# A change to a kernel

A Trainium2 kernel in Tile. Each change is traced through the code before it is run; then its result is given, and at the end why.

## The inputs

From the reference program:

~~~python
D_MODEL = 1024
BATCH = 1
SEQ = 512
DEPTH = 1
D_BRANCH = 512
N_BRANCHES = 3
EPS = 1e-6
GMLP_CHUNK = 128
GMLP_GROUPS = 4
GMLP_GDIM = D_BRANCH // GMLP_GROUPS
GLA_HEADS = 4
GLA_DK = D_BRANCH // 2 // GLA_HEADS
GLA_DV = D_BRANCH // GLA_HEADS
GLA_GATE_RANK = 16
GLA_GATE_TAU = 16.0
GLA_CHUNK = 64
DSA_HEADS = 4
DSA_HDIM = D_BRANCH // DSA_HEADS
DSA_IDX_HEADS = 4
DSA_IDX_DIM = 64
DSA_QBLOCK = 128
DSA_TOPK_MAX = 256
N_BUCKETS = 32
MAX_DISTANCE = 128
N_GROUPS = 4
EXPERTS_PER_GROUP = 4
N_EXPERTS = N_GROUPS * EXPERTS_PER_GROUP
D_EXPERT = 256
TOPK_IN_GROUP = 2
IN_SIZES = (
    D_BRANCH, D_BRANCH,
    GLA_HEADS * GLA_DK, GLA_HEADS * GLA_DK,
    GLA_HEADS * GLA_DV, GLA_HEADS * GLA_DV,
    GLA_GATE_RANK,
    DSA_HEADS * DSA_HDIM, DSA_HEADS * DSA_HDIM, DSA_HEADS * DSA_HDIM,
    DSA_IDX_HEADS * DSA_IDX_DIM, DSA_IDX_DIM, DSA_IDX_HEADS,
    N_BRANCHES * D_MODEL,
)
N_IN = sum(IN_SIZES)
kernel_name = "hybrid_gmlp_gla_dsa_hier_moe"
~~~

The reference program's inputs, by name, type and shape:

~~~text
x: float32 [1, 512, 1024]
c: float32 [1, 1024]
w_mod: float32 [1, 1024, 6144]
b_mod: float32 [1, 6144]
g_norm1: float32 [1, 1024]
g_norm2: float32 [1, 1024]
w_in: float32 [1, 1024, 7508]
gmlp_ln_g: float32 [1, 512]
gmlp_ln_b: float32 [1, 512]
gmlp_w_s: float32 [1, 4, 128, 128]
gmlp_b_s: float32 [1, 4, 128]
gla_w_gate2: float32 [1, 16, 256]
gla_b_gate: float32 [1, 256]
gla_norm_g: float32 [1, 128]
dsa_qnorm_g: float32 [1, 128]
dsa_knorm_g: float32 [1, 128]
rel_bias: float32 [32, 4]
w_branch: float32 [1, 3, 512, 1024]
b_branch_gate: float32 [1, 3, 1024]
w_out: float32 [1, 1024, 1024]
w_group: float32 [1, 1024, 4]
b_group: float32 [1, 4]
w_router: float32 [1, 1024, 16]
b_router: float32 [1, 16]
w_exp_gate: float32 [1, 16, 1024, 256]
w_exp_up: float32 [1, 16, 1024, 256]
w_exp_down: float32 [1, 16, 256, 1024]
~~~

## The kernel

This version passes the check below. Parts that the changes do not touch are left out, as marked.

~~~python
import math
from contextlib import ExitStack
from types import SimpleNamespace
import numpy as np
import concourse.bass as bass
import concourse.tile as tile
from concourse import mybir
from concourse.bass import ds
from concourse._compat import with_exitstack
FT = mybir.dt.float32
FR = mybir.dt.float32r
I32 = mybir.dt.int32
AF = mybir.ActivationFunctionType
OP = mybir.AluOpType
AX = mybir.AxisListType
PSUM = bass.MemoryType.PSUM
DRAM = bass.MemoryType.DRAM
S = 512
D = 1024
NT = 4
EPS = 1e-6
TOPK = 128
NEG = -1e30
OFF = -3e38
TILES_T = (["sp", "iq0", "iq1"] + [f"gq{i}" for i in range(2)] + [f"gk{i}" for i in range(2)]
           + [f"au{i}" for i in range(4)] + [f"ga{i}" for i in range(24)])
COLS = {"au": 0, "av": 512, "gq": 1024, "gk": 1280, "gv": 1536, "gr": 2048, "lr": 2560, "dq": 2576,
        "dk": 3088, "dv": 3600, "iq": 4112, "ik": 4368, "iw": 4432, "ga": 4436}
TOK = [n + str(i) for n in ("gv", "gr", "av", "dq", "dk", "dv") for i in range(2)]
C_IOTA, C_TOK, C_KC, C_KT, C_KE, C_KO, C_LST = 0, 128, 132, 181, 229, 278, 327
C_END = 455
LV = [1, 2, 4, 8, 16, 32, 64]
def constants():
# ... lines 34 to 39 left out
        same = blk[:, None] == blk[None, :]
# ... lines 41 to 67 left out
    oh = (np.arange(32)[:, None] == bucket[::-1][None, :]).astype(np.float32)
    return np.eye(128, dtype=np.float32), c, neg, oh, tl
def lay_out(a):
    f = {k: np.ascontiguousarray(v) for k, v in a.items()}
# ... lines 72 to 98 left out
    o["w_mod"] = f["w_mod"][0]
    o["b_mod"] = f["b_mod"]
    o["g_norm2"] = f["g_norm2"]
    o["lnv"] = np.concatenate([f["gmlp_ln_g"], f["gmlp_ln_b"], f["gmlp_b_s"].reshape(1, 512)], 1)
    o["gnorm"] = f["gla_norm_g"]
    o["w_s"] = f["gmlp_w_s"][0]
    o["wg2"] = f["gla_w_gate2"][0]
    o["bg2"] = f["gla_b_gate"]
    o["rel"] = f["rel_bias"]
    o["w_branch"] = f["w_branch"][0]
    o["w_out"] = f["w_out"][0]
    o["wr"] = np.concatenate([f["w_group"][0], np.zeros((D, 7), np.float32), f["w_router"][0]], 1)
    o["br"] = np.concatenate([f["b_group"], np.full((1, 7), OFF, np.float32), f["b_router"]], 1)
    o["w_eg"] = f["w_exp_gate"][0]
    o["w_eu"] = f["w_exp_up"][0]
    o["w_ed"] = f["w_exp_down"][0]
    return o
PV_G1, PV_SH, PV_SC, PV_BG, PV_Q, PV_K, PV_C, PV_G2 = 0, 8, 16, 24, 48, 49, 50, 58
def bcast(ap, n, off=0, p=128):
    return bass.AP(tensor=ap.tensor, offset=ap.offset + off, ap=[[0, p], [1, n]])
class Weave:
    def __init__(self):
        self.q, self.t, self.n = [], 0, 0
    def start(self, gen, delay=0):
        self.q.append((self.t + delay, self.n, gen))
        self.n += 1
    def tick(self):
        due = sorted(e for e in self.q if e[0] <= self.t)
        self.q = [e for e in self.q if e[0] > self.t]
        for _, n, g in due:
            d = next(g, None)
            if d is not None:
                self.q.append((self.t + d, n, g))
        self.t += 1
    def drain(self):
        while self.q:
            self.tick()
@with_exitstack
def trunk(ctx: ExitStack, tc: tile.TileContext, I, out, dbg=None):
    nc = tc.nc
    dbg = dbg or {}
    def dump(name, ap):
        if name in dbg:
            nc.sync.dma_start(dbg[name], ap)
    V, A, G, T, SY = nc.vector, nc.scalar, nc.gpsimd, nc.tensor, nc.sync
    consts = ctx.enter_context(tc.tile_pool(name="consts", bufs=1))
    dram = ctx.enter_context(tc.tile_pool(name="dram", bufs=1, space=DRAM))
    pmm = ctx.enter_context(tc.tile_pool(name="pmm", bufs=3, space=PSUM))
    pms = ctx.enter_context(tc.tile_pool(name="pms", bufs=5, space=PSUM))
    sm = ctx.enter_context(tc.tile_pool(name="sm", bufs=2))
    ph1 = ExitStack()
    def pool(name, st=ph1, bufs=1, side="left"):
        return st.enter_context(tc.tile_pool(name=name, bufs=bufs, side=side, reuse_waits="tile"))
    bt_ = pool("bt_", ctx)
    bp = pool("bp")
    sp_ = pool("sp_", bufs=9)
    wps = ExitStack()
    mp = pool("mp", wps)
    ws = pool("ws", wps, bufs=4)
    hps = ExitStack()
    c1 = pool("c1", hps)
    hp = pool("hp", hps, side="right")
    ctx.enter_context(tc.manual_schedule())
    BUFS = {"Y": 2, "YB": 2, "MG": 2, "T1": 1, "T2": 1, "T3": 1, "E": 2}
    def bank(name="ms"):
        return (pmm if name == "mm" else pms).tile([128, 512], FT, name="bank_" + name)
    def sml(name="s"):
        return sp_.tile([128, 512], FT, name=name, tag="s")
    def big(tag, name, dt=FT, n=2048):
        return {"Y": bp, "YB": mp, "T1": mp, "T2": mp}.get(tag, bt_).tile([128, n], dt, name=name, tag=tag, bufs=BUFS[tag])
    def pair(tag, name):
        return [big(tag, name + x, FR).rearrange("p (k t) -> p k t", k=4) for x in "hl"]
    def mm3(o, l, r, first, last):
        for i, (a, b) in enumerate(((0, 0), (0, 1), (1, 0))):
            T.matmul(o, l[a], r[b], start=first and i == 0, stop=last and i == 2)
    def rsqrt(dst, src, scale, n):
        t = sm.tile([128, n], FT, name="rs_t", tag="rs_t", bufs=3)
        V.tensor_scalar(t, src, scale, EPS, OP.mult, OP.add)
        G.tensor_tensor(dst, t, mhalf[:, 0:n], OP.pow)
    def split(hi, lo, src, eng=None, scale=None):
        if scale is None:
            A.activation(hi, src, AF.Copy)
            (eng or V).tensor_tensor(lo, src, hi.bitcast(FT), OP.subtract)
        else:
            A.activation(hi, src, AF.Copy, scale=scale)
            V.scalar_tensor_tensor(lo, src, scale, hi.bitcast(FT), OP.mult, OP.subtract)
    ident = consts.tile([128, 128], FT, name="ident")
    pv = consts.tile([128, 66], FT, name="pv")
    A.dma_start(pv, I["pv"])
    A.dma_start(ident, I["id"])
    mhalf = consts.tile([128, 16], FT, name="mhalf")
    ones_c = consts.tile([128, 128], FT, name="ones_c")
    G.memset(mhalf, -0.5)
    G.memset(ones_c, 1.0)
    xt_ = [big("T3", "xa"), big("E", "xb")]
    xts = [xt_[ti // 2][:, (ti % 2) * 1024:(ti % 2) * 1024 + 1024] for ti in range(NT)]
    for ti in range(NT):
        SY.dma_start(xts[ti], I["x"][ti * 128:(ti + 1) * 128])
    wmr, first_raw = [], {}
    def load_mod(dc):
        t = big(("Y", "YB")[dc % 2], "wmod").rearrange("p (k h c) -> p k h c", k=8, h=2)
        a = I["w_mod"]
        for h in range(2):
            SY.dma_start(t[:, :, h, :], bass.AP(tensor=a.tensor, offset=a.offset + dc * 128 + 1024 * h,
                                                ap=[[8 * 6144, 128], [6144, 8], [1, 128]]))
        wmr.append(t)
    def load_unit(src, k):
        raw = ws.tile([128, 1024], FT, name="raw", bufs=3)
        SY.dma_start(raw.rearrange("p (k c) -> p k c", k=k), src)
        return raw
    def split_unit(raw, k, hl=None, eng=None):
        hi, lo = hl or (ws.tile([128, 1024], FR, name="whi"), ws.tile([128, 1024], FR, name="wlo"))
        split(hi, lo, raw, eng)
        return [t.rearrange("p (k c) -> p k c", k=k) for t in (hi, lo)]
    def first_load(i):
        first_raw[i] = load_unit(I["w_t"][i].rearrange("p (k c) -> p k c", k=8), 8)
    mgt = [big("MG", f"mg_{i}", FR) for i in range(2)]
    fu = {}
    def first_split(i):
        hl = None if i < 4 else [mgt[j][:, (i - 4) * 1024:(i - 3) * 1024] for j in range(2)]
        fu[i] = split_unit(first_raw[i], 8, hl, G)
    load_mod(0)
    first_load(0)
    load_mod(1)
    first_load(1)
    th = sm.tile([128, 8], FT, name="c_th")
    A.activation(th, pv[:, PV_C:PV_C + 8], AF.Tanh, scale=0.5)
    c_act = consts.tile([128, 8], FT, name="c_act")
    V.scalar_tensor_tensor(th, th, 1.0, pv[:, PV_C:PV_C + 8], OP.add, OP.mult)
    V.tensor_scalar(c_act, th, 0.5, None, OP.mult)
    bsc = consts.tile([128, 8], FT, name="bsc")
    V.tensor_scalar(bsc, pv[:, PV_SC:PV_SC + 8], 1.0, None, OP.add)
    bgh = consts.tile([128, 24], FT, name="bgh")
    V.tensor_scalar(bgh, pv[:, PV_BG:PV_BG + 24], 0.5, None, OP.mult)
    gqk = consts.tile([128, 1], FT, name="gqk")
    V.tensor_tensor(gqk, pv[:, PV_Q:PV_Q + 1], pv[:, PV_K:PV_K + 1], OP.mult)
    hT = [hp.tile([128, 8, 512], FR, name="hTh"), hp.tile([128, 8, 512], FR, name="hTl")]
    xnT = [big("T1", "xnT0").rearrange("p (k t) -> p k t", k=4), big("T2", "xnT1").rearrange("p (k t) -> p k t", k=4)]
    ss = sm.tile([128, 4], FT, name="ss", bufs=1)
    rstd = sm.tile([128, 4], FT, name="rstd1", bufs=1)
    for ti in range(NT):
        scr = big("E", "scr", n=1024)
        A.activation(scr, xts[ti], AF.Square, accum_out=ss[:, ti:ti + 1])
        rsqrt(rstd[:, ti:ti + 1], ss[:, ti:ti + 1], 1.0 / D, 1)
        V.tensor_scalar(xts[ti], xts[ti], rstd[:, ti:ti + 1], None, OP.mult)
    def x_t(dc):
        b = bank()
        for ti in range(NT):
            T.transpose(b[:, ti * 128:(ti + 1) * 128], xts[ti][:, dc * 128:(dc + 1) * 128], ident)
        def evac():
            if dc % 2 or dc > 3:
                A.activation(xnT[dc // 4][:, dc % 4], b, AF.Copy)
            else:
                V.tensor_copy(xnT[dc // 4][:, dc % 4], b)
        return evac
    mods_ = {}
    def mod_gemv(dc):
# ... lines 256 to 267 left out
    def mod_apply(dc):
        md = mods_.pop(dc)
        mc = sm.tile([128, 2], FT, name="mc", bufs=3)
        V.tensor_scalar(mc[:, 0:1], md[:, 0:1], pv[:, PV_SH + dc:PV_SH + dc + 1], None, OP.add)
        V.tensor_scalar(mc[:, 1:2], md[:, 1:2], bsc[:, dc:dc + 1], pv[:, PV_G1 + dc:PV_G1 + dc + 1], OP.add, OP.mult)
        hf = sml("hf")
        A.activation(hf, xnT[dc // 4][:, dc % 4], AF.Identity, bias=mc[:, 0:1], scale=mc[:, 1:2])
        split(hT[0][:, dc], hT[1][:, dc], hf)
    sb = {}
    def first_mm(i, dc):
        if i not in sb:
            sb[i] = bank("mm" if i < 3 else "ms")
        mm3(sb[i], [x[:, dc] for x in fu[i]], [x[:, dc] for x in hT], dc == 0, dc == 7)
    def first_c(dc):
        n = min(2 * (dc + 1), 6)
        for i in range(n):
            for d in (range(dc + 1) if i >= n - 2 and dc < 3 else (dc,)):
                first_mm(i, d)
    loads = [(load_mod, 2), (first_load, 2), (first_load, 3), (load_mod, 3), (first_load, 4), (first_load, 5), (load_mod, 4),
             (load_mod, 5), (load_mod, 6), (load_mod, 7)]
    for dc in range(9):
        for _ in range((3, 3, 2, 1, 1, 0, 0, 0, 0)[dc]):
# ... lines 290 to 294 left out
        if dc < 8:
            mod_gemv(dc)
        ev = [x_t(i) for i in {1: (3, 4), 2: (5,), 3: (6,), 4: (7,)}.get(dc, ())]
        if dc == 0:
            first_split(0)
# ... lines 300 to 308 left out
    TLr = c1.tile([128, 1280], FR, name="TLr")
    tl0 = big("E", "tl0")
    SY.dma_start(tl0, I["tl"])
    mk = c1.tile([128, 768], mybir.dt.uint8, name="mk")
    masks = [mk[:, 128 * i:128 * (i + 1)] for i in range(6)]
    neg0 = c1.tile([128, 128], FT, name="neg0")
# ... lines 315 to 319 left out
    gnb = c1.tile([128, 128], FT, name="gnb")
    SY.dma_start(gnb, bcast(I["gnorm"], 128))
    t5 = sml("t5")
    relt = sm.tile([32, 4], FT, name="relt", bufs=1)
    SY.dma_start(t5[0:32, :], I["t5"])
    SY.dma_start(relt, I["rel"])
    u_d = dram.tile([4, 640], FT, name="u_d")
    m_d = dram.tile([128, 4, 640], FT, name="m_d")
    mod_d = dram.tile([2, 1024], FT, name="mod_d")
    wv = Weave()
    R = SimpleNamespace()
    sc_t = [None]
    bg = []
    def fill(n):
        for _ in range(min(n, len(bg))):
            bg.pop(0)()
# ... lines 336 to 338 left out
    def add_units(lst):
        i0 = len(units)
        units.extend(lst)
        return list(range(i0, len(units)))
    def prefetch(upto_split, upto_load, maxs=1):
        while pos_["load"] < min(upto_load, len(units)) and pos_["load"] < pos_["split"] + 3:
            u = pos_["load"]
            uraw[u] = load_unit(*units[u][1:3])
            pos_["load"] += 1
        n = 0
        while pos_["split"] < min(upto_split, pos_["load"]) and n < maxs:
            u = pos_["split"]
            kind, src, k = units[u][:3]
# ... lines 352 to 357 left out
    def need(us):
        while us and pos_["split"] <= us[-1]:
            prefetch(us[-1] + 1, us[-1] + 3)
    rounds_per_tick = [1]
    def chunk(us, fn):
        need(us)
        wv.tick()
        fn()
        n, u = 0, us[-1] + 1
        while u < len(units) and n < 2:
            n += units[u][0] == "w"
            u += 1
        prefetch(u, u + 3)
        fill(rounds_per_tick[0])
    def job_t(name, evac):
        us = add_units([("w", I["w_t"][TILES_T.index(name)].rearrange("p (k c) -> p k c", k=8), 8)])
        def run():
            b = bank("mm")
            for hf in range(2):
                def go(hf=hf):
                    g = usplit[us[0]]
                    for kt in range(4 * hf, 4 * hf + 4):
                        mm3(b, [x[:, kt] for x in g], [x[:, kt] for x in hT], kt == 0, kt == 7)
                chunk(us, go)
            evac(b)
        jobs.append(run)
    def job_m(name, evac):
        i = 2 * TOK.index(name)
        us = add_units([("w", I["w_m"][i + q].rearrange("p (k c) -> p k c", k=4), 4) for q in range(2)])
        def run():
            for j in range(2):
                b = bank("mm")
                for t in range(2):
                    def go(t=t):
                        g = [usplit[u] for u in us]
                        ti = 2 * j + t
                        for kt in range(8):
                            mm3(b[:, t * 256:t * 256 + 256], [x[:, kt, ti * 128:(ti + 1) * 128] for x in hT],
                                [x[:, kt % 4] for x in g[kt // 4]], kt == 0, kt == 7)
                    chunk(us, go)
                evac(b.rearrange("p (t c) -> p t c", t=2), j)
        jobs.append(run)
    def job_a(hf, kt, q, fn):
        a = I["w_mod"]
        src = bass.AP(tensor=a.tensor, offset=a.offset + kt * 6144 + 2048 + 2048 * hf + 1024 * q, ap=[[8 * 6144, 128], [1, 1024]])
        add_units([(fn, src.rearrange("p (k c) -> p k c", k=1), 1)])
    def job_f(fn):
        jobs.append(fn)
    def go_all():
        while jobs:
            jobs.pop(0)()
    def indexer():
# ... lines 410 to 423 left out
        V.tensor_copy(gqk_t[:, 1, 0], sb[5])
        yield 1
        wv.start(gate_decay(gaug))
        iwb = bank()
        for ti in range(NT):
            T.transpose(iwb[:, 4 * ti:4 * ti + 4], iwT[32:36, ti * 128:(ti + 1) * 128], ident[32:36, 32:36])
        iw = c1.tile([128, 16], FT, name="iw")
# ... lines 431 to 435 left out
        uz = sm.tile([4, 128], FT, name="uz", bufs=1)
# ... lines 437 to 439 left out
        SY.dma_start(m_d, bass.AP(tensor=u_d.tensor, offset=u_d.offset, ap=[[0, 128], [640, 4], [1, 640]]))
        yield 2
        lst = []
        for ti in (1, 2, 3):
            wd = 128 * (ti + 1)
            sc = c1.tile([128, wd], FT, name=f"sc{ti}")
            sc_t.append(sc)
            for h in range(4):
# ... lines 448 to 458 left out
                if h % 2:
                    yield 1
            dg = sc[:, ti * 128:(ti + 1) * 128]
            G.affine_select(dg, dg, [[-1, 128]], OP.is_ge, -1e38, base=0, channel_multiplier=1)
            def rnd(sc=sc, r=0):
                m8 = sm.tile([128, 8], FT, name="m8", bufs=4)
                V.max(m8, sc)
                V.match_replace(sc, m8, sc, -3e38)
                if r == TOPK // 8 - 1:
                    V.tensor_scalar(sc, sc, -3e38, NEG, OP.not_equal, OP.mult)
            for r in range(TOPK // 8):
                lst.append((r, ti, rnd))
        for r, _, f in sorted(lst, key=lambda a: (a[0], a[1])):
            bg.append(lambda f=f, r=r: f(r=r))
    gqk_t = big("T1", "gqkT").rearrange("p (a h t) -> p a h t", a=2, h=2)
    st = {}
    def gate_decay(gaug):
        ghl = big("E", "ghl", FR).rearrange("p (a t c) -> p a t c", a=2, t=4)
        st["ghl"] = ghl
        ms = []
# ... lines 479 to 494 left out
        dump("ghl", ghl.bitcast(FT))
        yield None
    def gla():
        ghl, gv, sg, yb = st["ghl"], st["gv"], st["sg"], st["yb"]
# ... lines 499 to 512 left out
        def scale_qk(E, lv, half):
            B = (LV + [128, 256])[lv]
            e5 = E.rearrange("p (n u b) -> p n u b", u=2, b=B)
            for u in range(2):
                src = gqk_t[:, 1 - u, half].rearrange("p (n u b) -> p n u b", u=2, b=B)
                (V if u else G).tensor_tensor(e5[:, :, u, :], e5[:, :, u, :], src[:, :, u, :], OP.mult)
        def decay(E, grp, hc, ti):
            b = bank()
            parts = [(0, 512, grp * 512)]
            if grp and ti % 2:
                parts = [(0, 384, 512), (384, 128, 1024)]
            for o, n, c0 in parts:
                for k in range(2):
                    T.matmul(b[:, o:o + n], ghl[:, k, ti, hc], TLr[:, c0:c0 + n], start=k == 0, stop=k == 1)
            A.activation(E[:, :, ti * 128:(ti + 1) * 128], b.rearrange("p (l t) -> p l t", l=4), AF.Exp)
        def finish(half, AD, AO1, AO2):
            yts = []
            for q in range(2):
# ... lines 531 to 541 left out
                oss = sm.tile([128, 4], FT, name="oss")
# ... lines 543 to 546 left out
                ors = sm.tile([128, 4], FT, name="ors")
# ... lines 548 to 553 left out
                yts.append(yt)
                yield 1
            yield 1
            for q in range(2):
                b = bank()
                for ti in range(NT):
                    T.transpose(b[:, ti * 128:(ti + 1) * 128], yts[q][:, ti * 128:(ti + 1) * 128], ident)
                split(yb[0][:, 2 * half + q], yb[1][:, 2 * half + q], b)
                yield 1
        for half in range(2):
            hc = slice(half * 128, half * 128 + 128)
            AD = [c1.tile([128, 512], FT, name=f"AD{q}") for q in range(2)]
            AO1 = [c1.tile([128, 512], FT, name=f"AO1{q}") for q in range(2)]
            AO2 = [c1.tile([128, 256], FT, name=f"AO2{q}") for q in range(2)]
            for q in range(2):
                G.memset(AD[q], 0.0)
            for grp in range(2):
                E = big("E", "E").rearrange("p (l t) -> p l t", l=4)
                for ti in range(2):
                    decay(E, grp, hc, ti)
                yield 1
                for ti in range(2, 4):
                    decay(E, grp, hc, ti)
                if grp == 0:
                    for q in range(2):
                        pairs(AD, q, 0, gqk_t[:, 1, half], gqk_t[:, 0, half], 0)
                yield 1
                scale_qk(E[:, 0], 4 * grp, half)
                scale_qk(E[:, 1], 4 * grp + 1, half)
                yield 1
                for l in range(4):
                    lv = 4 * grp + l
                    if l + 2 < 4:
                        scale_qk(E[:, l + 2], lv + 2, half)
                    for q in range(2):
                        if lv < 7:
                            pairs(AD, q, 0, E[:, l], E[:, l], lv + 1 if lv < 5 else LV[lv])
                        else:
# ... lines 592 to 596 left out
                            A.activation(AO2[q], b[:, 0:256], AF.Copy)
                    yield 1
            E2 = sml("E2")
            b = bank()
# ... lines 601 to 608 left out
            scale_qk(E2, 8, half)
            yield 1
            for q in range(2):
                hb = 64 * q
# ... lines 613 to 616 left out
                A.activation(AO1[q], b, AF.Copy)
            yield 1
            yield from finish(half, AD, AO1, AO2)
        dump("ybh", yb[0].bitcast(FT))
        dump("ybl", yb[1].bitcast(FT))
        st["gla_done"] = True
    def gmlp_ln():
        av = st["av"]
# ... lines 625 to 632 left out
        A.activation(av, av, AF.Gelu_apprx_tanh)
        yield 1
        G.affine_select(w4, w4, [[0, 4], [-1, 128]], OP.is_ge, 0.0, base=0, channel_multiplier=1)
        for ti in range(NT):
            bs = sm.tile([128, 6], FT, name="bst")
            mv = sm.tile([128, 2], FT, name="bmv")
            V.bn_stats(bs, av[:, ti])
            V.bn_aggr(mv, bs)
            rv = sm.tile([128, 1], FT, name="lrs")
# ... lines 642 to 644 left out
            G.tensor_tensor(av[:, ti], av[:, ti], lnv[1], OP.add)
            yield 1
        b = bank()
        for g in range(4):
            T.transpose(b[:, g * 128:(g + 1) * 128], wsr[:, g * 128:(g + 1) * 128], ident)
        A.activation(wsT, b, AF.Copy)
    def gmlp_mix():
        av, au, wsT, lnv, ya = st["av"], st["au"], st["wsT"], st["lnv"], st["ya"]
        A.activation(au, au, AF.Gelu_apprx_tanh)
        yield 1
        for g in range(4):
            b = bank()
# ... lines 657 to 662 left out
            G.tensor_tensor(t, t, au[:, g], OP.mult)
            yield 1
            split(ya[0][:, g], ya[1][:, g], t)
        dump("yah", ya[0].bitcast(FT))
        dump("yal", ya[1].bitcast(FT))
    wv.start(indexer())
    def ev_gk1(b):
        V.tensor_copy(gqk_t[:, 1, 1], b)
        dump("gqk", gqk_t)
    job_t("gk1", ev_gk1)
    def f():
        st["av"] = big("YB", "av").rearrange("p (t c) -> p t c", t=4)
        st["au"] = big("YB", "au").rearrange("p (t c) -> p t c", t=4)
        st["ya"] = pair("Y", "ya")
    job_f(f)
    for i in range(2):
        def ev(b, j, i=i):
            A.activation(st["av"][:, 2 * j:2 * j + 2, i * 256:(i + 1) * 256], b, AF.Copy)
        job_m(f"av{i}", ev)
    job_f(lambda: wv.start(gmlp_ln()))
    for g in range(4):
        def ev(b, g=g):
            A.activation(st["au"][:, g], b, AF.Copy)
        job_t(f"au{g}", ev)
    job_f(lambda: wv.start(gmlp_mix()))
    def f():
        st["gv"] = big("T2", "gv").rearrange("p (t c) -> p t c", t=4)
        st["sg"] = big("T3", "sg").rearrange("p (t c) -> p t c", t=4)
        st["yb"] = pair("YB", "yb")
        V.tensor_scalar(gnb, gnb, 0.5, None, OP.mult)
    for i in range(2):
        def ev(b, j, i=i):
            A.activation(st["gv"][:, 2 * j:2 * j + 2, i * 256:(i + 1) * 256], b, AF.Copy)
        if i == 0:
            job_f(f)
        job_m(f"gv{i}", ev)
    job_f(lambda: wv.start(gla(), 1))
    for i in range(2):
        def ev(b, j, i=i):
            t = sml("gth").rearrange("p (t c) -> p t c", t=2)
            A.activation(t, b, AF.Tanh, scale=0.5)
            V.scalar_tensor_tensor(t, t, 1.0, b, OP.add, OP.mult)
            for q in range(2):
                G.tensor_tensor(st["sg"][:, 2 * j:2 * j + 2, i * 256 + q * 128:i * 256 + q * 128 + 128],
                                t[:, :, q * 128:(q + 1) * 128], gnb[:, None, :].to_broadcast([128, 2, 128]), OP.mult)
        job_m(f"gr{i}", ev)
    def job_up(n, i):
        us = add_units([("w", I["w_branch"][n].rearrange("(k p) d -> p k d", p=128)[:, :, i * 256:i * 256 + 256], 4)])
        def run():
            y = st["y" + "abc"[n]]
            for q in range(2):
                dt = 2 * i + q
                b = bank("mm")
                def go():
                    g = usplit[us[0]]
                    c = slice(q * 128, q * 128 + 128)
                    for k in range(4):
                        mm3(b, [x[:, k, c] for x in g], [x[:, k] for x in y], k == 0, k == 3)
                chunk(us, go)
                m = st["mg"][dt // 4][:, dt % 4]
                t = st["gate", n, dt]
                if n == 0:
                    V.scalar_tensor_tensor(m, t, 1.0, b, OP.add, OP.mult)
                else:
                    u = sml("ut")
                    V.scalar_tensor_tensor(u, t, 1.0, b, OP.add, OP.mult)
                    if n == 1:
                        G.tensor_tensor(m, m, u, OP.add)
                    else:
                        V.tensor_tensor(u, m, u, OP.add)
                        split(st["mgs"][0][dt // 4][:, dt % 4], st["mgs"][1][dt // 4][:, dt % 4], u, scale=0.5)
        jobs.append(run)
    def branch(n):
        for i in range(4):
            for q in range(2):
                dt = 2 * i + q
                def ev(b, dt=dt):
                    t = sml("gate")
                    A.activation(t, b, AF.Tanh, scale=0.5, bias=bgh[:, 8 * n + dt:8 * n + dt + 1])
                    st["gate", n, dt] = t
                job_t(f"ga{8 * n + dt}", ev)
            job_up(n, i)
    def f():
        st["mg"] = [big("MG", "mg").rearrange("p (k t) -> p k t", k=4) for _ in range(2)]
    job_f(f)
    branch(0)
    def f():
        while not st.get("gla_done"):
            wv.tick()
        st["qT"] = big("T1", "qT").rearrange("p (h t) -> p h t", h=4)
        st["kT"] = big("T2", "kT").rearrange("p (h t) -> p h t", h=4)
        st["dv"] = big("T3", "dv").rearrange("p (t c) -> p t c", t=4)
    job_f(f)
    def qk_norm(qr, nm, i, j):
        dst = st["qT" if nm == "dq" else "kT"]
        sq = sml("sq")
        qr4 = qr.rearrange("p (a c) -> p a c", a=4)
        G.tensor_tensor(sq, qr, qr, OP.mult)
        s4 = sm.tile([128, 4], FT, name="qss")
        r4 = sm.tile([128, 4], FT, name="qrs")
        yield 1
        V.tensor_reduce(s4, sq.rearrange("p (a c) -> p a c", a=4), AX.X, OP.add)
        rsqrt(r4, s4, 1.0 / 128, 4)
        V.tensor_tensor(qr4, qr4, r4[:, :, None].to_broadcast([128, 4, 128]), OP.mult)
        yield 1
        pt = bank()
        for a in range(4):
            T.transpose(pt[:, a * 128:(a + 1) * 128], qr4[:, a], ident)
        o = dst[:, 2 * i:2 * i + 2, 256 * j:256 * j + 256].rearrange("p h (t x) -> p t h x", t=2)
        pi = pt.rearrange("p (t h x) -> p t h x", t=2, h=2)
        if nm == "dq":
            A.activation(o, pi, AF.Copy, scale=gqk)
        else:
            A.activation(o, pi, AF.Copy)
    def mod_unit(hf, kt, q):
        def fn(raw):
            if (kt, q) == (0, 0):
                st["acc", hf] = big("E", "acc")
            acc = st["acc", hf]
            c = slice(1024 * q, 1024 * q + 1024)
            if kt == 0:
                V.tensor_scalar(acc[:, c], raw, c_act[:, 0:1], None, OP.mult)
            else:
                V.scalar_tensor_tensor(acc[:, c], raw, c_act[:, kt:kt + 1], acc[:, c], OP.mult, OP.add)
        return fn
    def mod_rows(hf):
        acc = st["acc", hf]
        o = st["mod", hf] = big("T3" if hf else "E", "modb")
        for j in range(4):
            s = slice(j * 512, (j + 1) * 512)
            bm = sml("bm")
            A.dma_start(bm, bcast(I["b_mod"], 512, off=2048 * (hf + 1) + j * 512))
            g2 = None
            if hf and j < 2:
                g2 = sml("g2")
                A.dma_start(g2, bcast(I["g_norm2"], 512, off=512 * j))
            b = bank()
            T.matmul(b, ones_c, acc[:, s], start=True, stop=True)
            yield 1
            if g2 is None:
                V.tensor_tensor(o[:, s], b, bm, OP.add)
            else:
                V.tensor_tensor(bm, b, bm, OP.add)
                V.scalar_tensor_tensor(o[:, s], bm, 1.0, g2, OP.add, OP.mult)
            if hf == (j < 2):
                A.dma_start(mod_d[1 - hf:2 - hf, 512 * (j % 2):512 * (j % 2) + 512], (o if g2 is None else bm)[0:1, s if g2 is None else slice(0, 512)])
            yield 1
    def router_consts():
        lst = sml("lst")[:, 0:128]
        A.dma_start(lst, I["cst"][:, C_LST:C_END])
        A.dma_start(R.mcol, mod_d.rearrange("a (k p) -> p a k", p=128))
        yield 5
        V.tensor_copy(R.ones, ones_c)
        V.tensor_copy(R.lst, lst)
        V.tensor_copy(R.tok, R.cst[:, C_TOK:C_TOK + 4, None].to_broadcast([128, 4, 4]))
        V.scalar_tensor_tensor(R.mcol[:, 0], R.mcol[:, 0], 1.0, pv[:, PV_G2:PV_G2 + 8], OP.add, OP.mult)
        t = sml("shw")[:, 0:216].rearrange("p (k n) -> p k n", k=8)
        V.tensor_tensor(t, R.wrs, R.mcol[:, 1, :, None].to_broadcast([128, 8, 27]), OP.mult)
        V.tensor_tensor(R.wrs, R.wrs, R.mcol[:, 0, :, None].to_broadcast([128, 8, 27]), OP.mult)
        t2 = sml("shr")
        V.tensor_reduce(t2[:, 0:27], t.rearrange("p k n -> p n k"), AX.X, OP.add)
        b = bank()
        T.matmul(b[:, 0:27], ones_c, t2[:, 0:27], start=True, stop=True)
        yield 1
        V.tensor_tensor(R.brb, R.brb, b[:, 0:27], OP.add)
    mods = [(hf, kt, q) for hf in (1, 0) for kt in range(8) for q in range(2)]
    def some_mods(n):
        for _ in range(min(n, len(mods))):
            m = mods.pop(0)
            job_a(*m, mod_unit(*m))
    for nm in ("dq", "dk"):
        for i in range(2):
            def ev(b, j, i=i, nm=nm):
                qr = sml("qr")
                A.activation(qr, b.rearrange("p t c -> p (t c)"), AF.Copy)
                wv.start(qk_norm(qr, nm, i, j), 1)
            job_m(f"{nm}{i}", ev)
            some_mods(3)
    for i in range(2):
        def ev(b, j, i=i):
            A.activation(st["dv"][:, 2 * j:2 * j + 2, i * 256:(i + 1) * 256], b, AF.Copy)
        job_m(f"dv{i}", ev)
        some_mods(3)
    def attend(h, ti):
        wd = 128 * (ti + 1)
        qT, kT, dv = st["qT"], st["kT"], st["dv"]
        if ti == 0:
            bt = sml("bt")
            SY.dma_start(bt, bass.AP(tensor=m_d.tensor, offset=m_d.offset + h * 640 + 127, ap=[[4 * 640 - 1, 128], [1, 512]]))
            st["bt", h] = bt
            st["yc_b", h] = bank()
            yield 1
        bt = st["bt", h]
        b = bank()
        T.matmul(b[:, 0:wd], qT[:, h, ti * 128:(ti + 1) * 128], kT[:, h, 0:wd], start=True, stop=True)
        L = sml("L")
        V.scalar_tensor_tensor(L[:, 0:wd], b[:, 0:wd], 128 ** -0.5, bt[:, 384 - 128 * ti:512], OP.mult, OP.add)
        mx, nm, z, rz = [sm.tile([128, 1], FT, name=n, bufs=3) for n in ("mx", "nmx", "z", "rz")]
        ng = neg0 if ti == 0 else sc_t[ti]
        V.tensor_tensor_reduce(L[:, 0:wd], L[:, 0:wd], ng, 1.0, -3e38, OP.add, OP.max, mx)
        V.tensor_scalar(nm, mx, -1.0, None, OP.mult)
        A.activation(L[:, 0:wd], L[:, 0:wd], AF.Exp, bias=nm, accum_out=z)
        V.reciprocal(rz, z)
        V.tensor_scalar(L[:, 0:wd], L[:, 0:wd], rz, None, OP.mult)
        yield 2
        pt = bank()
        for si in range(ti + 1):
            T.transpose(pt[:, si * 128:(si + 1) * 128], L[:, si * 128:(si + 1) * 128], ident)
        pT = sml("pT")
        A.activation(pT[:, 0:wd], pt[:, 0:wd], AF.Copy)
        yield 1
        yb_ = st["yc_b", h]
        for si in range(ti + 1):
            T.matmul(yb_[:, ti * 128:(ti + 1) * 128], dv[:, si, h * 128:(h + 1) * 128],
                     pT[:, si * 128:(si + 1) * 128], start=si == 0, stop=si == ti)
        if ti == 3:
            yc = st["yc"]
            split(yc[0][:, h], yc[1][:, h], yb_)
            if h == 3:
                st["att_done"] = True
                dump("ych", yc[0].bitcast(FT))
                dump("ycl", yc[1].bitcast(FT))
    def f():
        fill(len(bg))
        st["yc"] = pair("Y", "yc")
        n = 0
        for h in range(4):
            for ti in range(NT):
                wv.start(attend(h, ti), n + (2 if ti == 0 else 3))
                n += 1
    job_f(f)
    for i in range(4):
        for q in range(2):
            dt = 2 * i + q
            def ev(b, dt=dt):
                t = sml("gate")
                A.activation(t, b, AF.Tanh, scale=0.5, bias=bgh[:, 8 + dt:8 + dt + 1])
                st["gate", 1, dt] = t
            job_t(f"ga{8 + dt}", ev)
            some_mods(1)
        job_up(1, i)
        some_mods(1)
    RAWS = ["E"] + ["X"] * 4 + ["MG", "MG", "Y", "Y"]
    order = list(range(16)) + ["x"]
    raws = {}
    ex_v = []
    def expert_src(e, i):
        nm, k = (("w_eg", 8), ("w_eu", 8), ("w_ed", 2))[i]
        src = I[nm][e] if isinstance(e, int) else I[nm][ds(e, 1)].rearrange("e k f -> (e k) f")
        return src.rearrange("(p k) f -> p (k f)", k=k)
    def load_raw(j):
        if j >= 51:
            return
        e = order[j // 3]
        if e == "x":
            if not ex_v:
                ex_v.append(nc.sync.value_load(R.ex_i[0:1, 0:1], min_val=0, max_val=15))
            e = ex_v[0]
        n = len(RAWS)
        if j < n:
            raws[j] = R.rawx.tile([128, 2048], FT, name="raw_x") if RAWS[j] == "X" else big(RAWS[j], "raw_e")
        else:
            raws[j] = raws[j - n]
        SY.dma_start(raws[j], expert_src(e, j % 3))
    def load_x():
        st["x1"] = [big("Y", "x1").rearrange("p (t c) -> p t c", t=2) for _ in range(2)]
        for j in range(2):
            SY.dma_start(st["x1"][j], I["x"][256 * j:256 * j + 256].rearrange("(t p) d -> p t d", p=128))
    def f():
        while not st.get("att_done"):
            wv.tick()
        st["mgs"] = [[big(t, "mgs", FR).rearrange("p (k t) -> p k t", k=4) for t in r] for r in (("T1", "T2"), ("YB", "YB"))]
        wv.start(mod_rows(1), 1)
        wv.start(mod_rows(0), 9)
    some_mods(99)
    job_f(f)
    branch(2)
    def f():
        for i in range(2):
            dump(f"mg{i}", st["mg"][i])
        hps.close()
        rp = pool("rp", ctx, side="right")
        R.sm2 = pool("sm2", ctx, 2, side="right")
        for n, shp, dt in (("cst", [C_LST], FT), ("wrs", [8, 27], FT), ("brb", [27], FT), ("ex_i", [1], I32), ("ssp", [4, 4], FT),
                           ("rs2", [4], FT), ("LG", [4, 27], FT), ("EL", [4, 22], FT), ("MT", [2, 4, 8], FT), ("comb", [4, 16], FT),
                           ("mem", [4, 16], FR), ("ones", [128], FR), ("lst", [128], FR), ("tok", [4, 4], FR), ("e16", [4, 16], FT), ("e4", [4, 4], FT), ("z", [2, 4], FT), ("nmem", [4, 16], FT), ("mcol", [2, 8], FT), ("pos", [4, 16], FT),
                           ("tw", [16, 4, 4], FR), ("twx", [4, 4], FR), ("posx", [4], FT), ("key", [49], FT), ("pa", [4, 16], FT),
                           ("cnt", [16], FT), ("nov_i", [1], I32), ("nover", [1], FT)):
            setattr(R, n, rp.tile([128] + shp, dt, name=n))
        G.memset(R.EL, OFF)
        G.memset(R.MT, OFF)
        A.dma_start(R.wrs, I["wr"].rearrange("(k p) n -> p k n", p=128))
        A.dma_start(R.brb, bcast(I["br"], 27))
        A.dma_start(R.cst, I["cst"][:, 0:C_LST])
        wv.start(router_consts(), 1)
        R.rawx = pool("rawx", ctx, bufs=4, side="right")
        load_raw(0)
        load_raw(1)
    jobs.insert(len(jobs) - 1, f)
    h2_d = dram.tile([512, 1024], FT, name="h2_d")
    X1 = lambda t: st["x1"][t // 2][:, t % 2]
    xT, part = {}, [0] * 4
    def out_evac(t, c0, n, b):
        c = slice(c0, c0 + n)
        u = sml("mx1")[:, 0:n]
        V.tensor_tensor(u, b, st["mod", 0][:, c], OP.mult)
        V.tensor_tensor(X1(t)[:, c], X1(t)[:, c], u, OP.add)
        sq = sml("sq2")[:, 0:n]
        A.activation(sq, X1(t)[:, c], AF.Square, scale=1.0 / 32, accum_out=R.ssp[:, t, part[t]:part[t] + 1])
        part[t] += 1
    def x1_t(t, c0, n, eng=None):
        b = bank()
        for i in range(0, n, 128):
            T.transpose(b[:, i:i + 128], X1(t)[:, c0 + i:c0 + i + 128], ident)
        d = sml("x1T")
        if eng is None:
            A.activation(d[:, 0:n], b[:, 0:n], AF.Copy)
        else:
            eng.tensor_copy(d[:, 0:n], b[:, 0:n])
        for i in range(0, n, 128):
            xT[t, (c0 + i) // 128] = d[:, i:i + 128]
    def logits(t, ks, last=7, b=None):
        b = b or bank()
        for k in ks:
            T.matmul(b[:, 0:27], xT.pop((t, k)), R.wrs[:, k], start=k in (0, 4), stop=k in (3, 7))
        if 3 in ks:
            V.tensor_copy(R.LG[:, t], b[:, 0:27])
        elif 7 in ks:
            V.tensor_tensor(R.LG[:, t], R.LG[:, t], b[:, 0:27], OP.add)
        return b
    def norm_pre(t):
        for i in range(1, 3):
            V.tensor_tensor(R.ssp[:, t, 0:1], R.ssp[:, t, 0:1], R.ssp[:, t, i:i + 1], OP.add)
    def norm2(t):
        s = R.sm2.tile([128, 1], FT, name="ms2")
        V.scalar_tensor_tensor(s, R.ssp[:, t, 3:4], EPS, R.ssp[:, t, 0:1], OP.add, OP.add)
        G.tensor_tensor(R.rs2[:, t:t + 1], s, mhalf[:, 0:1], OP.pow)
    def norm_lg(t):
        V.scalar_tensor_tensor(R.LG[:, t], R.LG[:, t], R.rs2[:, t:t + 1], R.brb, OP.mult, OP.add)
    def h2_rows(t, hf, eng=None):
        s = slice(hf * 512, hf * 512 + 512)
        s2 = slice(1024 + hf * 512, 1024 + hf * 512 + 512)
        h2 = sml("h2")
        if eng is None:
            V.scalar_tensor_tensor(h2, X1(t)[:, s], R.rs2[:, t:t + 1], st["mod", 1][:, s], OP.mult, OP.mult)
        else:
            A.activation(h2, X1(t)[:, s], AF.Copy, scale=R.rs2[:, t:t + 1])
            G.tensor_tensor(h2, h2, st["mod", 1][:, s], OP.mult)
        G.tensor_tensor(h2, h2, st["mod", 0][:, s2], OP.add)
        SY.dma_start(h2_d[t * 128:(t + 1) * 128, s], h2)
    def out_rows(t):
        SY.dma_start(out[t * 128:(t + 1) * 128], X1(t))
    def route(t):
        lg, el, m1, m2 = R.LG[:, t], R.EL[:, t], R.MT[:, 0, t], R.MT[:, 1, t]
        V.tensor_reduce(m1[:, 0:1], lg[:, 0:4], AX.X, OP.max)
        r = R.sm2.tile([128, 11], FT, name="rt_g")
        V.match_replace(r, m1, lg[:, 0:11], -OFF)
        ng = R.sm2.tile([128, 4], FT, name="rt_n")
# ... lines 1021 to 1023 left out
        m8 = R.sm2.tile([128, 8], FT, name="rt_8")
        V.max(m8, el[:, 0:16])
        V.tensor_copy(m2[:, 0:2], m8[:, 0:2])
        r2 = R.sm2.tile([128, 22], FT, name="rt_r")
# ... lines 1028 to 1030 left out
    def weights():
        e16, e4, z = R.e16, R.e4, R.z
        V.tensor_tensor(e16, R.EL[:, :, 0:16], R.MT[:, 1, :, 0:1].to_broadcast([128, 4, 16]), OP.subtract)
        V.tensor_tensor(e4, R.LG[:, :, 0:4], R.MT[:, 0, :, 0:1].to_broadcast([128, 4, 4]), OP.subtract)
        A.activation(e16, e16, AF.Exp)
        A.activation(e4, e4, AF.Exp)
        V.tensor_tensor(e16, e16, R.mem.bitcast(FT), OP.mult)
        V.tensor_reduce(z[:, 0], e16, AX.X, OP.add)
        V.tensor_reduce(z[:, 1], e4, AX.X, OP.add)
        V.tensor_tensor(z[:, 0], z[:, 0], z[:, 1], OP.mult)
        V.reciprocal(z[:, 0], z[:, 0])
        V.tensor_tensor(R.comb, e16, z[:, 0, :, None].to_broadcast([128, 4, 16]), OP.mult)
    def tile_chain(t):
        x1_t(t, 512, 512)
        norm_pre(t)
        norm2(t)
        yield 1
        logits(t, range(4, 8))
        norm_lg(t)
        h2_rows(t, 0)
        h2_rows(t, 1)
        out_rows(t)
        route(t)
# ... lines 1054 to 1059 left out
    def out_mm(t, g, kts):
        if (t, g) not in ob:
            ob[t, g] = bank("mm")
        for kt in kts:
            mm3(ob[t, g][:, 0:256], [m[kt // 4][:, kt % 4, t * 128:(t + 1) * 128] for m in st["mgs"]],
                [x[:, kt % 4] for x in usplit[us_o[2 * g + kt // 4]]], kt == 0, kt == 7)
    def half_t(t):
        x1_t(t, 0, 512)
        yield 1
        logits(t, range(4))
    def f():
        load_x()
        k7 = range(7)
        seq = [(t, g) for g in range(2) for t in range(4)] + [(0, 2), (1, 2), (0, 3), (1, 3), (2, 2), (2, 3), (3, 2), (3, 3)]
        for t, g in seq:
            parts = {(0, 0): [(0, k7)], (1, 0): [(1, k7), (0, (7,)), (1, (7,))]}.get((t, g), [(t, range(8))])
            def go():
                for t_, kts in parts:
                    out_mm(t_, g, kts)
            chunk(us_o[:2 * g + 2], go)
            for t_ in {(0, 0): (), (1, 0): (0, 1)}.get((t, g), (t,)):
                if (t_, g) == (3, 3):
                    norm_pre(3)
                out_evac(t_, 256 * g, 256, ob[t_, g][:, 0:256])
            if g == 1:
                wv.start(half_t(t), 1)
            elif g == 3 and t < 3:
                wv.start(tile_chain(t), 1)
            for j in {(3, 1): (2,), (0, 2): (3,), (1, 2): (4,), (0, 3): (5,), (1, 3): (6,), (3, 2): (7,)}.get((t, g), ()):
                load_raw(j)
    job_f(f)
    go_all()
    wv.drain()
    wps.close()
    es = ExitStack()
    gp = pool("gp", es, bufs=3)
    ep = pool("ep", es, bufs=2)
    wfull = {}
    def w_units(e):
# ... lines 1099 to 1101 left out
        def gu_unit(q, i, eng):
            if i == 0:
                gu.append([gp.tile([128, 4, 512], FR, name="gu" + x) for x in "hl"])
            k, c = slice(4 * q, 4 * q + 4), slice(i * 256, i * 256 + 256)
            split(gu[q][0][:, :, c], gu[q][1][:, :, c], r[i][:, k], eng)
        def dn_unit(q, eng):
            dn.append([ep.tile([128, 1024], FR, name=f"dn{x}{q}", bufs=1) for x in "hl"])
            split(dn[q][0], dn[q][1], r[2][:, q], eng)
        nx = lambda i: load_raw(3 * e + i + len(RAWS))
        return [lambda: gu_unit(0, 0, V), lambda: gu_unit(0, 1, G), lambda: (gu_unit(1, 0, V), nx(0)), lambda: (gu_unit(1, 1, G), nx(1)),
                lambda: dn_unit(0, V), lambda: (dn_unit(1, V), nx(2))]
    posT = R.pos.rearrange("p t e -> p e t")
    oh_, X_, wsl_, idx_, XT_, act_, aT_ = {}, {}, {}, {}, {}, {}, {}
    def one_hot(e, po=None):
        if po is None:
            po = R.posx if order[e] == "x" else posT[:, order[e]]
        oh = sp_.tile([128, 512], FR, name="oh", tag="s").rearrange("p (t j) -> p t j", t=4)
        V.tensor_tensor(oh, R.cst[:, None, C_IOTA:C_IOTA + 128].to_broadcast([128, 4, 128]),
                        po[:, :, None].to_broadcast([128, 4, 128]), OP.is_equal)
        oh_[e] = oh
    def slot_rows(e, b=None):
        if b is None:
            b = bank()
            for ti in range(NT):
                T.matmul(b[:, 0:4], oh_[e][:, ti], R.tok[:, ti], start=ti == 0, stop=ti == 3)
        idx = R.sm2.tile([128, 1], I32, name="idx", bufs=6)
        V.tensor_copy(idx, b[:, 0:1])
        X = st["mod", 1][:, 0:1024] if e % 3 == 2 else ep.tile([128, 1024], FT, name="X")
        G.indirect_dma_start(X, None, h2_d, bass.IndirectOffsetOnAxis(idx[:, 0:1], 0))
        X_[e], idx_[e] = X, idx
    def slot_w(e):
        twe = R.twx if order[e] == "x" else R.tw[:, order[e]]
        b, oh = bank(), oh_.pop(e)
        for ti in range(NT):
            T.matmul(b[:, 0:4], oh[:, ti], twe[:, ti], start=ti == 0, stop=ti == 3)
        wsl = R.sm2.tile([128, 2], FT, name="wsl", bufs=6)
        V.tensor_copy(wsl, b[:, 1:3])
        V.tensor_tensor(wsl[:, 0:1], wsl[:, 0:1], wsl[:, 1:2], OP.add)
        wsl_[e] = wsl
        return b
    def slots(e):
        slot_rows(e, slot_w(e))
    def x_rows(e):
        X = X_.pop(e)
        XT = [ep.tile([128, 8, 128], FR, name="XT" + x) for x in "hl"]
        for hf in range(2):
            b = bank()
            for k in range(4):
                T.transpose(b[:, k * 128:(k + 1) * 128], X[:, 4 * hf + k::8], ident)
            s = slice(4 * hf, 4 * hf + 4)
            split(XT[0][:, s], XT[1][:, s], b.rearrange("p (k t) -> p k t", k=4))
        XT_[e] = XT
    gb = {}
    def gate_up(e, kts):
        if e not in gb:
            gb[e] = bank("mm")
        for kt in kts:
            mm3(gb[e], [x[:, kt] for x in XT_[e]], [x[:, kt % 4] for x in wfull[e][0][kt // 4]], kt == 0, kt == 7)
    def activate(e):
        b, act = gb.pop(e), sml("act")
        A.activation(act[:, 0:256], b[:, 0:256], AF.Silu)
        V.tensor_tensor(act[:, 0:256], act[:, 0:256], b[:, 256:512], OP.mult)
        act_[e] = act
    def act_t(e):
        b, act = bank(), act_.pop(e)
        for k in range(2):
            T.transpose(b[:, k * 128:(k + 1) * 128], act[:, k:256:2], ident)
        aT = [sp_.tile([128, 512], FR, name="aT", tag="s")[:, 0:256].rearrange("p (k t) -> p k t", k=2) for _ in range(2)]
        split(aT[0], aT[1], b[:, 0:256].rearrange("p (k t) -> p k t", k=2))
        aT_[e] = aT
    def down(e):
        dn, aT = wfull[e][1], aT_.pop(e)
        y = st["mod", 0][:, 1024 * (e % 2):1024 * (e % 2) + 1024]
        for j in range(2):
            b = bank()
            c = slice(j * 512, j * 512 + 512)
            for k in range(2):
                mm3(b, [x[:, k] for x in aT], [x[:, c] for x in dn[k]], k == 0, k == 1)
            V.scalar_tensor_tensor(y[:, c], b, wsl_[e][:, 0:1], st["mod", 1][:, 1024 + 512 * j:1536 + 512 * j], OP.mult, OP.mult)
        G.indirect_dma_start(out, bass.IndirectOffsetOnAxis(idx_[e][:, 0:1], 0), y, None, compute_op=OP.add)
# ... lines 1182 to 1209 left out
    UN = [w_units(0)]
# ... lines 1211 to 1225 left out
    def choose(tiles):
        t = lambda n, k: tiles.tile([128, k], FT, name=n)
# ... lines 1228 to 1240 left out
        m64 = tiles.tile([128, 4, 16], FT, name="km64")
# ... lines 1242 to 1252 left out
    def overflow():
        V.memset(R.key, 1.0)
        V.tensor_tensor(R.key[:, 0:48].rearrange("p (e c) -> p e c", c=3), R.cnt[:, :, None].to_broadcast([128, 16, 3]),
                        R.cst[:, C_KT:C_KT + 48].rearrange("p (e c) -> p e c", c=3), OP.is_gt)
        V.tensor_reduce(R.nover, R.key[:, 0:48], AX.X, OP.add)
        V.tensor_scalar(R.nov_i, R.nover, -1.0, 0.0, OP.add, OP.max)
        V.tensor_tensor(R.key, R.key, R.cst[:, C_KC:C_KC + 49], OP.mult)
        choose(R.sm2)
# ... lines 1261 to 1268 left out
    NE = len(order)
    for e in range(NE + 1):
        none = [lambda: None] * 6
        UN.append(w_units(e + 1) if e + 1 < NE else none)
        U = UN[e + 1][:4] + UN[e][4:]
# ... lines 1274 to 1303 left out
    def expert(rv):
        raw = []
        for i in range(3):
            raw.append(lp.tile([128, 2048], FT, name=f"raw{i}"))
            SY.dma_start(raw[i], expert_src(rv, i))
        oh = lp.tile([128, 4, 128], FR, name="oh")
# ... lines 1310 to 1314 left out
        idx = lp.tile([128, 1], I32, name="idx")
        V.tensor_copy(idx, b[:, 0:1])
        wsl = lp.tile([128, 2], FT, name="wsl")
        V.tensor_copy(wsl, b[:, 1:3])
        V.tensor_tensor(wsl[:, 0:1], wsl[:, 0:1], wsl[:, 1:2], OP.add)
        X = lp.tile([128, 1024], FT, name="X")
        G.indirect_dma_start(X, None, h2_d, bass.IndirectOffsetOnAxis(idx[:, 0:1], 0))
        gu = [lp.tile([128, 8, 512], FR, name="gu" + x) for x in "hl"]
        dn = [lp.tile([128, 2, 1024], FR, name="dn" + x) for x in "hl"]
        XT = [lp.tile([128, 8, 128], FR, name="XT" + x) for x in "hl"]
# ... lines 1325 to 1337 left out
        act = lp.tile([128, 256], FT, name="act")
# ... lines 1339 to 1343 left out
        aT = [lp.tile([128, 2, 128], FR, name="aT" + x) for x in "hl"]
        split(aT[0], aT[1], b[:, 0:256].rearrange("p (k t) -> p k t", k=2))
        y = lp.tile([128, 1024], FT, name="y")
# ... lines 1347 to 1357 left out
def kernel(**inputs):
    import concourse.bacc as _bacc
    from concourse.bass_utils import run_bass_kernel_spmd as _run
    arrays = {f"in_{k}_dram": v for k, v in lay_out({k: np.asarray(v) for k, v in inputs.items()}).items()}
    nc = _bacc.Bacc("TRN2", target_bir_lowering=False, num_devices=1)
    I = {k[3:-5]: nc.dram_tensor(k, v.shape, mybir.dt.from_np(v.dtype), kind="ExternalInput").ap() for k, v in arrays.items()}
    out = nc.dram_tensor("out_0_dram", (S, D), FT, kind="ExternalOutput").ap()
    with tile.TileContext(nc) as tc:
        trunk(tc, I, out)
    r = _run(nc, [arrays], core_ids=[0])
    return r.results[0]["out_0_dram"].reshape(1, S, D)
~~~

## The check

Each version is built for the chip and then run in the instruction-level simulator with its race detector on. The run must end, and the outputs must be finite and agree with the reference within bounds. A version can fail by a data race, a semaphore race, a deadlock, NaN or inf, wrong values, a read of memory that it has not written, or a refusal by the build. The simulator fills memory that was never written with NaN and refuses most reads of bytes that still belong to an earlier tile. Tile gives a tile its slot at its first write; tiles of one tag take their slots in the order in which the code first writes them, while other ready work may be reordered; a deadlock over slots is found when the kernel is built.

## Change 1, to the kernel above

~~~diff
--- before.py
+++ after.py
@@ -165,7 +165,7 @@
     def sml(name="s"):
         return sp_.tile([128, 512], FT, name=name, tag="s")
     def big(tag, name, dt=FT, n=2048):
-        return {"Y": bp, "YB": mp, "T1": mp, "T2": mp}.get(tag, bt_).tile([128, n], dt, name=name, tag=tag, bufs=BUFS[tag])
+        return {"Y": mp, "YB": mp, "T1": bp, "T2": bp}.get(tag, bt_).tile([128, n], dt, name=name, tag=tag, bufs=BUFS[tag])
     def pair(tag, name):
         return [big(tag, name + x, FR).rearrange("p (k t) -> p k t", k=4) for x in "hl"]
     def mm3(o, l, r, first, last):
@@ -747,11 +747,8 @@
     job_f(f)
     branch(0)
     def f():
-        while not st.get("gla_done"):
-            wv.tick()
-        st["qT"] = big("T1", "qT").rearrange("p (h t) -> p h t", h=4)
-        st["kT"] = big("T2", "kT").rearrange("p (h t) -> p h t", h=4)
-        st["dv"] = big("T3", "dv").rearrange("p (t c) -> p t c", t=4)
+        st["qT"] = big("Y", "qT").rearrange("p (h t) -> p h t", h=4)
+        st["kT"] = big("Y", "kT").rearrange("p (h t) -> p h t", h=4)
     job_f(f)
     def qk_norm(qr, nm, i, j):
         dst = st["qT" if nm == "dq" else "kT"]
@@ -764,7 +761,7 @@
         V.tensor_reduce(s4, sq.rearrange("p (a c) -> p a c", a=4), AX.X, OP.add)
         rsqrt(r4, s4, 1.0 / 128, 4)
         V.tensor_tensor(qr4, qr4, r4[:, :, None].to_broadcast([128, 4, 128]), OP.mult)
-        yield 1
+        yield 2
         pt = bank()
         for a in range(4):
             T.transpose(pt[:, a * 128:(a + 1) * 128], qr4[:, a], ident)
@@ -821,6 +818,7 @@
         V.tensor_tensor(R.wrs, R.wrs, R.mcol[:, 0, :, None].to_broadcast([128, 8, 27]), OP.mult)
         t2 = sml("shr")
         V.tensor_reduce(t2[:, 0:27], t.rearrange("p k n -> p n k"), AX.X, OP.add)
+        yield 1
         b = bank()
         T.matmul(b[:, 0:27], ones_c, t2[:, 0:27], start=True, stop=True)
         yield 1
@@ -838,6 +836,11 @@
                 wv.start(qk_norm(qr, nm, i, j), 1)
             job_m(f"{nm}{i}", ev)
             some_mods(3)
+    def f():
+        while not st.get("gla_done"):
+            wv.tick()
+        st["dv"] = big("T3", "dv").rearrange("p (t c) -> p t c", t=4)
+    job_f(f)
     for i in range(2):
         def ev(b, j, i=i):
             A.activation(st["dv"][:, 2 * j:2 * j + 2, i * 256:(i + 1) * 256], b, AF.Copy)
@@ -884,7 +887,7 @@
                 dump("ycl", yc[1].bitcast(FT))
     def f():
         fill(len(bg))
-        st["yc"] = pair("Y", "yc")
+        st["yc"] = [big(t, "yc", FR).rearrange("p (k t) -> p k t", k=4) for t in ("T1", "T2")]
         n = 0
         for h in range(4):
             for ti in range(NT):
@@ -902,7 +905,7 @@
             some_mods(1)
         job_up(1, i)
         some_mods(1)
-    RAWS = ["E"] + ["X"] * 4 + ["MG", "MG", "Y", "Y"]
+    RAWS = ["E"] + ["X"] * 4 + ["MG", "MG", "T1", "T2"]
     order = list(range(16)) + ["x"]
     raws = {}
     ex_v = []
@@ -925,13 +928,13 @@
             raws[j] = raws[j - n]
         SY.dma_start(raws[j], expert_src(e, j % 3))
     def load_x():
-        st["x1"] = [big("Y", "x1").rearrange("p (t c) -> p t c", t=2) for _ in range(2)]
+        st["x1"] = [big(t, "x1").rearrange("p (t c) -> p t c", t=2) for t in ("T1", "T2")]
         for j in range(2):
             SY.dma_start(st["x1"][j], I["x"][256 * j:256 * j + 256].rearrange("(t p) d -> p t d", p=128))
     def f():
         while not st.get("att_done"):
             wv.tick()
-        st["mgs"] = [[big(t, "mgs", FR).rearrange("p (k t) -> p k t", k=4) for t in r] for r in (("T1", "T2"), ("YB", "YB"))]
+        st["mgs"] = [[big(t, "mgs", FR).rearrange("p (k t) -> p k t", k=4) for t in r] for r in (("Y", "Y"), ("YB", "YB"))]
         wv.start(mod_rows(1), 1)
         wv.start(mod_rows(0), 9)
     some_mods(99)
~~~

### Trace

1. Diff in order.
 - `big`: tag "Y" moves from `bp` to `mp`; "T1" and "T2" move from `mp` to `bp`.
 - First `f` after `branch(0)`: the `gla_done` loop goes; `qT`, `kT` move from T1, T2 to Y, Y; the `dv` allocation goes.
 - `qk_norm`: `yield 1` becomes `yield 2` before the transposes.
 - `router_consts`: one added `yield 1` before the `ones_c` matmul.
 - New `f` between the dk and dv jobs: the `gla_done` loop and `dv` on T3.
 - `yc` moves to T1, T2; `RAWS` entries 7 and 8 to T1, T2; `x1` to T1, T2; the hi half of `mgs` to Y, Y.

2. Does the pool swap cost space? BUFS gives Y two slots and T1, T2 one each, all 2048 fp32 columns (8 KiB). `bp` had 2 slots and has 2; `mp` had 4 and has 4. No growth.

3. Does anything on Y outlive `wps.close()`? Y now carries the even `wmod` tiles, `ya`, `qT`/`kT` and the hi `mgs`. The last reads of `mgs` are in `out_mm`, inside `go_all()`. `x1`, `raws[7]` and `raws[8]` do live past the close, and they now sit on T1/T2 in `bp`. Consistent.

4. Are `qT`/`kT` safe on Y? The earlier holder is `ya`, read by `job_up(0, i)`, whose runs are all before this `f`. The dq and dk evacuations come later. `mgs` takes Y after `while not st.get("att_done")`, when the last attention matmul has been emitted. Closed.

5. Are `yc`, `x1` and the raws safe on T1/T2? `gqk_t` (T1) and `gv` (T2) are read by `gla`; `yc` is first written in `attend`, after the moved loop has run `gla` to its end. `yc` is read by `job_up(2, i)`, before `load_x`. Then `x1[0]` holds T1 and `x1[1]` T2, and raw 7 follows `x1[0]`, the same pairing that two rotating Y slots gave. `tile_chain(1)` starts after (1,3) and runs in the ticks of (2,2) and (2,3), ahead of `load_raw(7)` at (3,2). Closed.

6. Does the longer `qk_norm` overfill tag "s" (9 slots)? An evacuation comes every second chunk. `qr` lives from chunk k to k+5, so at most three `qr` and one `sq`, 4 tiles, exist together. `gla` adds two `yts` and temporaries, partly left out. No excess shows in the printed lines. The router's added `yield` only keeps `t2` one tick longer.

7. What else was held back by the removed loop? It stood before the dq jobs, and `some_mods(3)` follows dq0. `mod_unit(1, 0, 0)` does `st["acc", hf] = big("E", "acc")` and writes it on V. Tag E has `BUFS` 2. While `gla` runs, `ghl` and the level tile `E` are both on that tag. Formerly `gla` was complete by then. Question: is it complete now?

8. Ticks are counted by chunk. `wv.start(gla(), 1)` comes after gv1, so segment 0 of `gla` runs in chunk 2 after it, and segment s in chunk s+2. gr0 and gr1 give 8 chunks. `branch(0)` gives 8 × 2 for the gates and 4 × 2 for `job_up`, 24. dq0 is thus chunks 33 to 36, dq1 37 to 40.

9. Segments of `gla`: each `grp` has 3 + 4 yields, so 14 for two; the E2 and AO1 yields add 2; `finish` shows 5. That is 21 per half. Half 1 starts in segment 21, its `grp` 1 in segment 28 (chunk 30), and its l = 0, 1, 2, 3 are segments 31 to 34, chunks 33 to 36. E2 of half 1 is segment 35, chunk 37. Further yields in unseen lines would only make `gla` later.

10. When is `acc` first written? In chunk 33 `need(us)` makes both dq0 units split, so `pos_["split"]` stands at or beyond the first mod unit. After `fn()`, the loop counts only "w" units, so `u` passes three mod units and both dq1 units. `prefetch(u, u + 3)` loads the first mod unit if necessary and handles one unit at least. The handling lines are partly left out; the printed interface is that the unit's function takes its raw tile. On that reading the `V.tensor_scalar(acc[:, c], raw, c_act[:, 0:1], ...)` is emitted at the end of chunk 33.

11. Which E slot can it take? The half 1, `grp` 1 `E` still has users to come: in chunk 34, segment 32 (l = 1) calls `scale_qk(E[:, l + 2], ...)`, whose u = 1 half is `V.tensor_tensor` on `E[:, 3]`; `pairs` reads go on to chunk 36. The other slot holds `ghl`. Its last printed reads are the decays in segment 29, but the E2 block has its own `b = bank()` ahead of `scale_qk(E2, 8, half)`, in left-out lines; `TLr` has columns 1152 to 1280 that no printed `decay` uses, which points to a `ghl` read there.

12. Could the scheduler lift `E[:, 3]`'s V instruction above the `acc` write? The kernel enters `tc.manual_schedule()`, and the Trainium skill states VectorE's queue is strict FIFO. The `acc` write on V waits for a release of `E` or `ghl`; the release of `E` needs a V instruction behind that write; the release of `ghl` needs the E2 matmul, in a segment after it. That matmul's bank and later work also lie behind a stopped V. This is a cycle.

13. Could the mod unit be delayed enough? Only if `prefetch` held it until `need` in chunk 37, by which time `E` is finished with. No printed condition does so.

14. The Y/T1/T2 exchange holds together. The fault forecast is the lost wait for tag E: `acc` asks for a third slot of two while `gla` still has V work on `E`. The order follows from emission and would be found as a slot deadlock at the build. Remaining doubt lies in the hidden lines of `prefetch` and the E2 block.

Verdict before the run: it deadlocks (chance of passing: 22 in 100).

### Result

The version deadlocked.

~~~text
DeadlockException: Deadlock detected!
Tile raw_2704 (needed by I-2705, InstDMACopy from kernel.py::207) is waiting for a slot of tag 'raw' (without tag= or offset=, a tile's tag is its name) of pool 'ws' (bufs=3); all of that tag's slots are held by raw_2496, raw_2559, raw_2616.
Tile acc_2660 (needed by I-2661, InstTensorScalarPtr from kernel.py::781) is waiting for a slot of tag 'E' of pool 'bt_' (bufs=2); all of that tag's slots are held by E_2536, ghl_678.
If the tiles on a line above must be live at the same time, raise bufs= for their tag or give some of them another tag.
  line 1368, in kernel: with tile.TileContext(nc) as tc:
~~~

## Trying a fix

Steps 10 to 12 found it: `acc_2660` waits for tag 'E' of `bt_` (bufs=2), held by `E_2536` and `ghl_678`; `raw_2704` waits behind three held 'raw' tiles. The repair must queue the first `mod_unit` behind the moved `gla_done` loop.

~~~diff
--- before.py
+++ after.py
@@ -836,5 +836,4 @@
                 wv.start(qk_norm(qr, nm, i, j), 1)
             job_m(f"{nm}{i}", ev)
-            some_mods(3)
     def f():
         while not st.get("gla_done"):
~~~

During dk1, the lookahead in `chunk` stops after dv0's two "w" units, so the first mod unit waits for dv0's first chunk, behind the `gla_done` loop. By then `E` and `ghl` have their last uses emitted. All 32 mod units still run: 6 with dv, 12 with the gates, 14 from `some_mods(99)`, which `need` completes before `mod_rows`. That burst and tag "s" under overlapping `gla` and `qk_norm` remain the risk. Chance of passing: 85 in 100.

The patched version passed the check.

The run confirms that this deadlock goes once the mod units are queued behind the `gla_done` loop; the patched version was not run on a chip. The patch cures the fault and keeps dq and dk ahead of the loop. It gives up the mod units' overlap with them and leaves 14 for `some_mods(99)`. Larger `some_mods` counts after the gate jobs would spread those. The feared burst and tag "s" caused no failure. The try's "must" is too strict: the loop is one place to queue `acc` behind, and the message itself names more slots or another tag as further ways, which were not run.

## Why change 1 failed

A tile takes its slot at its first write and needs a free one of its tag; the rule comes from the message and the check's description. Under `tc.manual_schedule()`, a write stopped on V also stops what follows there. Before the change, the `while not st.get("gla_done")` loop stood ahead of the dq jobs, so `gla` had been emitted to its end before any mod unit.

On a chip. The build stops while the instructions are being ordered, so no program exists and nothing reaches a chip.

The trace in hindsight. The trace's forecast was right. Steps 7 to 12 decided it: the mod units' third request on E, dated by counting chunks against `gla` segments. The patched version bears this out, since moving the first mod units behind the loop was enough.

Step 5 says `tile_chain(1)` "runs in the ticks of (2,2) and (2,3)". With `wv.start(tile_chain(t), 1)` after (1,3), the next tick is too early, so the printed segments fall in (2,3) and (3,2). They still precede `load_raw(7)`, because `chunk` ticks before it, so the closing holds.

Step 13's "only if" is too strict. Segment 34, the last to use this `E`, is emitted in the tick of chunk 36, so a mod unit handled by the `prefetch` at the end of that chunk would already come after it.

Steps 8 and 9 hold on recount. Step 11's late `ghl` read and step 10's handling of a mod unit rested on left-out lines. So did step 11's `pairs` reads in chunk 36: the printed `pairs` calls on this `E` end at l = 2, in chunk 35, since at l = 3 `lv` is 7 and the left-out `else` branch is taken; the cycle does not need them. The message settles that `ghl` still held its slot and that `acc` was asked for.

To carry over. When a wait for one phase's end is moved later, look for lookahead work, such as the prefetched mod units here, that it also held back, and compare that work's tag slots with the tiles the phase still holds.
